# Modulated transformer layers: grouped attention, window pooling, convolved gated MLP, final norm

A Trainium2 kernel in raw Bass, and a series of changes to it. Each change is traced through the code, then its result is given.

The kernel runs `DEPTH` layers over prompt and sample tokens held feature-major in `x`, with raw per-engine streams ordered by counting semaphores. In each linear layer SP loads a weight tile, the scalar engine makes its `F32R` high part, the vector engine the remainder, and PE runs three split passes into `lin`. Attention walks `NU` units of block and head: PE computes scores into `lin[i % 2]`, the vector engine takes the row maximum, the scalar engine applies Exp into `prob`, the vector engine normalizes, PE transposes into `pair[2]`, the scalar engine copies that to `prob_t`, and `weigh` accumulates in `pair[3]`. The pool engine handles windowed sums, rotary products, gating and sums of squares. Modulation chunks from 2 on are accumulated in `mod_acc` and reduced by PE into `pair[2]` from column `MODP`, with `s_macc`, `s_mred` and `s_mod` ordering the handover.

## The inputs

The reference program's inputs, by name, type and shape:

~~~text
x_prompt: float32 [1, 128, 1024]
x_sample: float32 [1, 512, 1024]
cache_k: float32 [1, 2, 128, 2, 64]
cache_v: float32 [1, 2, 128, 2, 64]
c: float32 [1, 1024]
c_ctx: float32 [1024]
w_mod: float32 [2, 1024, 6144]
b_mod: float32 [2, 6144]
norm1_g: float32 [2, 1024]
w_in: float32 [2, 1024, 1280]
q_norm_g: float32 [2, 64]
k_norm_g: float32 [2, 64]
w_pool: float32 [2, 4, 128, 128]
pool_scale: float32 [2, 512]
w_out: float32 [2, 1024, 1024]
norm2_g: float32 [2, 1024]
w_up: float32 [2, 1024, 5632]
conv_w: float32 [2, 3, 5632]
conv_b: float32 [2, 5632]
w_down: float32 [2, 2816, 1024]
final_norm_g: float32 [1024]
~~~

## The kernel

This version passes the check below. Parts that the changes do not touch are left out, as marked.

~~~python
from contextlib import ExitStack
import numpy as np
import concourse.bass as bass
from concourse import mybir
F32 = mybir.dt.float32
F32R = mybir.dt.float32r
ALU = mybir.AluOpType
ACT = mybir.ActivationFunctionType
AX_X = mybir.AxisListType.X
P = 128
HALF = P // 2
EPS = 1e-6
GRID_W = 64
ROPE_THETA = 10000.0
WINDOWS = (2, 4, 8, 16)
PAD = max(WINDOWS) // 2
def ds(start, size):
    return bass.ds(start, size)
def shape_constants(n_prompt, n_sample, head_dim):
    ident = np.eye(P, dtype=np.float32)
    block = np.kron(np.eye(P // head_dim), np.ones((head_dim, head_dim))).astype(np.float32)
    ones = np.ones((P, P), np.float32)
# ... lines 23 to 39 left out
def build(nc, x_prompt, x_sample, cache_k, cache_v, c, c_ctx, w_mod, b_mod, norm1_g, w_in,
          q_norm_g, k_norm_g, w_pool, pool_scale, w_out, norm2_g, w_up, conv_w, conv_b,
          w_down, final_norm_g, consts, y_prompt, y_sample, new_k, new_v):
    DEPTH, D, IN_WIDTH = w_in.shape
    TP, TS = x_prompt.shape[1], x_sample.shape[1]
    T = TP + TS
    HALF_T = T // 2
    PAST = cache_k.shape[2]
    HD = cache_k.shape[4]
    KV = cache_k.shape[3] * HD
    NPOOL = w_pool.shape[1]
    AW = D - NPOOL * P
    NH = AW // HD
    GRP = NH // cache_k.shape[3]
    FF = w_down.shape[1]
    NK = D // P
    NT = T // P
    NQ = AW // P
    NF = FF // P
    NG = 2
    FG = NF // NG
    N_MOD = 6
    SCALE = float(HD) ** -0.5
    assert TP == P and TS % P == 0 and KV == P and PAST == P and NF % NG == 0 and HALF_T % 2 == 0
    SEG = ((0, 0, TP), (1, TP, T))
    N_IN, N_OUT = IN_WIDTH // P, NK
    PER_GROUP = 2 * FG + NK
    PER_LAYER = N_IN + N_OUT + NG * PER_GROUP
    IN_U, IN_K, IN_V, IN_Q = 0, NPOOL, NPOOL + 1, NPOOL + 2
    IN_COLUMN = [AW + 2 * KV + P * g for g in range(NPOOL)] + [AW, AW + KV] + [P * t for t in range(NQ)]
    NE = 1 + NQ
    E_TILE = [IN_K] + [IN_Q + t for t in range(NQ)]
    def tile_in(L):
        return L * PER_LAYER
    def tile_out(L):
        return tile_in(L) + N_IN
    def tile_up(L, g):
        return tile_out(L) + N_OUT + g * PER_GROUP
    def tile_down(L, g):
        return tile_up(L, g) + 2 * FG
    BLOCKS = [1, 0] + list(range(2, NT))
    UNITS = [(b, h) for b in BLOCKS for h in range(NH)]
    NU = len(UNITS)
    with ExitStack() as ctx:
        def sb(name, shape, dt=F32, at=ctx):
            return at.enter_context(nc.sbuf_tensor(name, shape, dt))
        def sem(name):
            return ctx.enter_context(nc.semaphore(name))
# ... lines 88 to 96 left out
        cos, sin = (cst[:, 3 * P + i * TS:3 * P + (i + 1) * TS] for i in range(2))
        edge = cst[:, 3 * P + 2 * TS:n_const].rearrange("p (g s e c) -> p g s e c", g=NPOOL, s=2, e=2)
        vec = sb("vec", [P, DEPTH, 3, P])
        mod = sb("mod", [P, DEPTH, N_MOD, 2, NK])
        gain = sb("gain", [P, DEPTH, 2, 2, NK])
        cond = sb("cond", [P, 2, NK])
        eps = sb("eps", [P, 1])
        wp = sb("wp", [P, NPOOL, P])
        past = sb("past", [P, 2, P])
        val = sb("val", [P, NT, P])
        k_out = sb("k_out", [P, P])
        sq = sb("sq", [P, 2, T])
        prob = sq
        ssum = sb("ssum", [P, T])
        rstd = sb("rstd", [P, T])
        v_feat = rstd
        small = sb("small", [P, 2, 4])
        rtok = sb("rtok", [P, NT])
        with ExitStack() as inputs:
            in_hi = sb("in_hi", [P, NK, T], F32R, at=inputs)
            in_lo = sb("in_lo", [P, NK, T], F32R, at=inputs)
            with ExitStack() as own:
                xin = sb("xin", [P, NT, D], at=own)
                rows = sb("rows", [P, DEPTH, 3, P], at=own)
                cond_rows = sb("cond_rows", [2 * NK, P], at=own)
                N_FIRST = 6
                w_first = sb("w_first", [P, N_FIRST, 2 * D], at=own)
            with ExitStack() as own:
                norm_t = sb("norm_t", [P, 2, T], at=own)
            with ExitStack() as own:
# ... lines 127 to 134 left out
                U_P, U_S = PAD, TP + 2 * PAD
                U_W = U_S + TS + PAD
# ... lines 137 to 146 left out
        pair = [ctx.enter_context(nc.psum_tensor(f"pair{i}", [P, 2 * 512], F32)) for i in range(4)]
        LIN0 = 512 - HALF_T
        lin = [pair[i][:, LIN0:LIN0 + T] for i in range(4)]
        MODP = 832
        V_BMOD, V_CONVB, V_N1, V_N2, V_PS, V_QG, V_KG = (0, 0), (0, 48), (0, 92), (0, 100), (0, 108), (0, 112), (0, 113)
        V_TAP = ((1, 0), (1, NF * 2), (2, 0))
        V_FIN = (2, 44)
        N_ROWS = (114, 88, 52)
        assert 2 * NF == 44 and NK == 8
        def v(L, place, i, n=1):
            return vec[:, L, place[0], ds(place[1] + i, n)]
# ... lines 158 to 192 left out
        def unit(C, k):
            return (C - 2) * NK + k
        def mlp_chunks(L, g):
            first = L * N_MOD + 5 + 3 * g
            return [C if C < DEPTH * N_MOD else None for C in range(first, first + 3)]
        def o_bank(pos):
            return pair[3][:, (pos % 2) * 512:(pos % 2) * 512 + NQ * P].rearrange("p (t c) -> p t c", t=NQ)
        def e_of(n):
            return E_TILE.index(n) if n in E_TILE else None
        def upd_out(L):
            return L * (1 + NG) * NK
        def upd_down(L, g):
            return upd_out(L) + (1 + g) * NK
        @block.sync
        def _(sp):
            def load_w(n, s, src, nk):
                if not isinstance(n, int) or n >= 2:
                    sp.wait_ge(s_wlo, n - 1)
                sp.dma_start(w_raw[:, s, 0:nk, :], src).then_inc(s_raw[s], 16)
            def load_mod(C, k, s):
                if C is None:
                    return
                if not isinstance(k, int) or unit(C, k) >= 2:
                    sp.wait_ge(s_macc, 2 * k + (2 * unit(C, 0) - 2))
                L, ch = C // N_MOD, C % N_MOD
                sp.dma_start(mod_raw[:, s, :], w_mod[L, ds(k * P, P), ch * D:(ch + 1) * D]).then_inc(s_mraw[s], 16)
            def load_first(k):
                if k >= N_FIRST:
                    sp.wait_ge(s_mfirst, k - N_FIRST + 1)
                sp.dma_start(w_first[:, k % N_FIRST, :], w_mod[0, k * P:(k + 1) * P, 0:2 * D]).then_inc(s_first[k], 16)
            def load_in(L, n):
                load_w(tile_in(L) + n, n % 2, w_in_v[L][:, :, IN_COLUMN[n]:IN_COLUMN[n] + P], NK)
            def load_out(L, m):
                load_w(tile_out(L) + m, m % 2, w_out_v[L][:, :, m * P:(m + 1) * P], NK)
            sp.dma_start(ident, consts[:, 0:P]).then_inc(s_const0, 16)
            for i, src in enumerate((c_ctx, c.rearrange("a d -> (a d)"))):
                sp.dma_start(cond_rows[i * NK:(i + 1) * NK, :], src.rearrange("(r c) -> r c", c=P)).then_inc(s_crow, 16)
            for src, at, n, t in ((b_mod, 0, 48, 0), (conv_b, 48, 44, 0), (norm1_g, 92, NK, 0), (norm2_g, 100, NK, 0),
                                  (pool_scale, 108, NPOOL, 0)):
                sp.dma_start(rows[at:at + n, :, t, :], src.rearrange("l (r c) -> r l c", c=P)).then_inc(s_rows, 16)
            for src, at in ((q_norm_g, 112), (k_norm_g, 113)):
                for i in range(2):
                    sp.dma_start(rows[at:at + 1, :, 0, i * HD:(i + 1) * HD],
                                 src.rearrange("l (r c) -> r l c", r=1)).then_inc(s_rows, 16)
            for tap, (t, at) in enumerate(V_TAP):
                sp.dma_start(rows[at:at + 2 * NF, :, t, :],
                             conv_w[:, tap, :].rearrange("l (r c) -> r l c", c=P)).then_inc(s_rows, 16)
            for L in range(DEPTH):
                sp.dma_start(rows[44:44 + NK, L, 2, :], final_norm_g.rearrange("(r c) -> r c", c=P)).then_inc(s_rows, 16)
            for k in range(4):
                load_first(k)
            sp.dma_start(xin[:, 0, :], x_prompt[0]).then_inc(s_x, 16)
            sp.dma_start(xin[:, 1:NT, :], x_sample[0].rearrange("(t p) d -> p t d", p=P)).then_inc(s_x, 16)
            sp.dma_start(cst[:, P:n_const], consts[:, P:n_const]).then_inc(s_const, 16)
            for k in range(4, NK):
                load_first(k)
            for n in range(4):
                load_in(0, n)
            for s in range(2):
                load_mod(2, s, s)
            for L in range(DEPTH):
                if L > 0:
                    sp.wait_ge(s_o, L * NU)
                sp.dma_start(past[:, 0, :], cache_k[0, L].rearrange("t h d -> t (h d)")).then_inc(s_past, 16)
                sp.dma_start(past[:, 1, :], cache_v[0, L].rearrange("t h d -> t (h d)")).then_inc(s_past, 16)
                sp.dma_start(wp[:, :, :], w_pool[L].rearrange("g c d -> c g d")).then_inc(s_wp, 16)
                units_at = {0: (2, 3), 1: (4, 5), 2: (6,), 3: (7,)} if L == 0 else {}
                for n in range(N_IN):
# ... lines 261 to 273 left out
                def load_up(j, L=L, g=0):
                    for s in range(2):
                        load_w(tile_up(L, g) + 2 * j + s, s,
                               w_up_v[L][:, :, ds(s * FF + (g * FG + j) * P, P)], NK)
                def load_down(i, L, g):
                    for s in range(2):
                        load_w(tile_down(L, g) + 2 * i + s, s,
                               w_down_v[L][:, g * FG:(g + 1) * FG, ds((2 * i + s) * P, P)], FG)
# ... lines 282 to 290 left out
                for g in range(NG):
                    A, B, C = mlp_chunks(L, g)
# ... lines 293 to 323 left out
            for b in range(NT):
                sp.wait_ge(s_yn, b + 1)
                dst = y_prompt[0] if b == 0 else y_sample[0, (b - 1) * P:b * P, :]
                sp.dma_start(dst, yout[:, b, :]).then_inc(s_out, 16)
            sp.wait_ge(s_out, 16 * (NT + 2 * DEPTH))
        @block.gpsimd
        def _(pool):
            pool.memset(eps[:, :], EPS).then_inc(s_eps, 1)
            def clear_sum(i):
                if i > 0:
                    pool.wait_ge(s_stat, i)
                pool.memset(ssum[:, :], 0.0).then_inc(s_ss0, 1)
            def add_squares(i, base, m):
                if isinstance(m, int) and m == 0:
                    pool.wait_ge(s_ss0, i + 1)
                else:
                    pool.wait_ge(s_ss, base + m)
                pool.wait_ge(s_sq, base + m + 1)
                pool.tensor_tensor(ssum[:, :], ssum[:, :], sq_slot(m), ALU.add).then_inc(s_ss, 1)
            def sq_slot(m):
                return sq[:, m % 2, :]
            clear_sum(0)
            for m in range(NK):
                add_squares(0, 0, m)
            for L in range(DEPTH):
                if L > 0:
                    pool.wait_ge(s_lin, tile_in(L))
                else:
                    pool.wait_ge(s_mfirst, NK)
                    pool.wait_ge(s_xe, NK)
                    pool.wait_ge(s_vec, DEPTH)
                for at in (0, U_P + TP, U_S + TS):
                    pool.memset(u[:, :, at:at + PAD], 0.0).then_inc(s_upad, 1)
                done = L * sum(range(1, NPOOL + 1))
                pool.wait_ge(s_upad, 3 * (L + 1))
                if L == 0:
                    pool.wait_ge(s_const, 16)
                for g in range(NPOOL):
                    pool.wait_ge(s_u, 2 * (L * NPOOL + g + 1))
                    src, lo, hi = u[:, g, :], 0, U_W
                    for r in range(g + 1):
# ... lines 365 to 376 left out
                    for s, (at, n) in enumerate(((U_P, TP), (U_S, TS))):
                        for e_, a0 in enumerate((at, at + n - PAD)):
                            pool.tensor_tensor(src[:, a0:a0 + PAD], src[:, a0:a0 + PAD], edge[:, g, s, e_, :],
                                               ALU.mult).then_inc(s_tree, 1)
                for e in range(NE):
                    E = L * NE + e
# ... lines 383 to 385 left out
                    pool.wait_ge(s_shuf, E + 1)
                    pool.tensor_tensor(rope[:, 1, :], rope[:, 0, :], sin, ALU.mult).then_inc(s_rp, 1)
                    pool.tensor_tensor(tgt, tgt, cos, ALU.mult).then_inc(s_rp, 1)
                    pool.wait_ge(s_rp, 2 * E + 2)
                    pool.tensor_tensor(tgt, tgt, rope[:, 1, :], ALU.add).then_inc(s_qk, 1)
# ... lines 391 to 394 left out
                for g in range(NG):
                    def gate(j, L=L, g=g):
                        n = (L * NG + g) * FG + j
                        pool.wait_ge(s_silu, n + 1)
                        pool.wait_ge(s_tap, 8 * n + 8)
                        pool.tensor_tensor(silu_a[:, :], silu_a[:, :], conv[:, 1, :], ALU.mult).then_inc(s_act, 1)
                        pool.wait_ge(s_act, n + 1)
                        pool.tensor_copy(act_hi[:, j, :], silu_a[:, :]).then_inc(s_ahi, 1)
                        pool.wait_ge(s_ahi, n + 1)
                        pool.tensor_tensor(act_lo[:, j, :], silu_a[:, :], act_hi[:, j, :].bitcast(F32),
                                           ALU.subtract).then_inc(s_alo, 1)
# ... lines 406 to 412 left out
        def _(act_e):
            def hi(n, s, nk):
                act_e.wait_ge(s_raw[s], 16 * slot_loads(n, s))
                if not isinstance(n, int) or n >= 2:
                    act_e.wait_ge(s_lin, n - 1)
                act_e.activation(w_hi[:, s, 0:nk, :], w_raw[:, s, 0:nk, :], ACT.Copy).then_inc(s_whi, 1)
            def slot_loads(n, s):
                return n // 2 + 1 if isinstance(n, int) else (n - s) // 2 + 1
            def hi_at(base, i, s, nk):
                act_e.wait_ge(s_raw[s], 16 * (i + (base // 2 + 1)))
                act_e.wait_ge(s_lin, 2 * i + (base + s - 1))
                act_e.activation(w_hi[:, s, 0:nk, :], w_raw[:, s, 0:nk, :], ACT.Copy).then_inc(s_whi, 1)
            def squares(count, upd, m):
                act_e.wait_ge(s_xupd, upd)
                if not isinstance(count, int) or count >= 2:
                    act_e.wait_ge(s_ss, count - 1)
                act_e.activation(sq[:, m % 2, :], x[:, m, :], ACT.Square).then_inc(s_sq, 1)
# ... lines 430 to 458 left out
            for L in range(DEPTH):
                act_e.wait_ge(s_mod, L * N_MOD + 2)
                norm(2 * L, L, 0)
                def q_std(e):
                    E = L * NE + e
                    act_e.wait_ge(s_qst, E + 1)
                    if e >= 2:
                        act_e.wait_ge(s_qn, E - 1)
                    act_e.activation(qk_rstd[:, e % 2, :], lin[3], ACT.Sqrt, bias=eps[:, :],
                                     scale=1.0 / HD).then_inc(s_qsd, 1)
                def q_hi(e):
                    act_e.wait_ge(s_qk, L * NE + e + 1)
                    for i in range(2):
                        a = i * HALF
                        act_e.activation(q_st[a:a + HALF, 2 * (e - 1) + i, :], qk[a:a + HALF, e % 3, :],
                                         ACT.Copy).then_inc(s_qs_hi, 1)
                for n in range(N_IN):
                    N = tile_in(L) + n
                    act_e.wait_ge(s_lin, N + 1)
                    e = e_of(n)
                    if e is not None:
                        E = L * NE + e
                        if e >= 2:
                            act_e.wait_ge(s_qst, E - 1)
                        else:
                            act_e.wait_ge(s_ss, (2 * L + 1) * NK)
                        act_e.activation(sq[:, E % 2, :], lin[n % 2], ACT.Square).then_inc(s_qsq, 1)
                        if e == 3:
                            act_e.wait_ge(s_qn, E - 2)
                        elif e > 3:
                            act_e.wait_ge(s_qs, 2 * (L * NQ + e - 3))
                        act_e.activation(qk[:, e % 3, :], lin[n % 2], ACT.Copy).then_inc(s_free, 1)
                    elif n == IN_V:
                        act_e.activation(v_feat[:, :], lin[n % 2], ACT.Copy).then_inc(s_free, 1)
                    hi(N + 2, n % 2, NK)
                    if n > 0 and e_of(n - 1) is not None:
                        q_std(e_of(n - 1))
                    if n == IN_Q + 1:
                        act_e.wait_ge(s_vt, L + 1)
                        if L > 0:
                            act_e.wait_ge(s_out, 16 * 2 * L)
                            act_e.wait_ge(s_o, L * NU)
                        act_e.activation(val[:, :, :], pair[2][:, 0:T].rearrange("p (t c) -> p t c", t=NT),
                                         ACT.Copy).then_inc(s_val, 1)
                        act_e.activation(keys[:, TP:TP + PAST], pair[2][:, T:T + P], ACT.Copy).then_inc(s_pk, 1)
                        act_e.wait_ge(s_val, L + 1)
                        act_e.dma_start(new_v[0, L].rearrange("t h d -> t (h d)"), val[:, 0, :]).then_inc(s_out, 16)
                        act_e.wait_ge(s_qk, L * NE + 1)
                        act_e.wait_ge(s_pk, L + 1)
                        for g in range(KV // HD):
                            for a in (g * HALF, (1 - g) * HALF):
                                act_e.activation(k_hi[a:a + HALF, g, :], keys[g * HALF:(g + 1) * HALF, :],
                                                 ACT.Copy).then_inc(s_ks_hi, 1)
                    if n == IN_Q + 2:
                        act_e.wait_ge(s_kt, L + 1)
                        act_e.activation(k_out[:, :], pair[2][:, T:T + P], ACT.Copy).then_inc(s_kout, 1)
                        act_e.wait_ge(s_kout, L + 1)
                        act_e.dma_start(new_k[0, L].rearrange("t h d -> t (h d)"), k_out[:, :]).then_inc(s_out, 16)
                        q_hi(1)
                    if n == IN_Q + 3:
                        q_hi(2)
                for g in range(NPOOL):
                    act_e.wait_ge(s_pm, L * NPOOL + g + 1)
                    act_e.activation(in_hi[:, NQ + g, :], lin[g % 2], ACT.Copy,
                                     scale=v(L, V_PS, g)).then_inc(s_phi, 1)
                    if g == 1:
                        q_std(NQ)
                q_hi(3)
                for i in range(NU + 2):
                    if i < NU:
                        un = L * NU + i
                        b, h = UNITS[i]
                        nkeys = P if b == 0 else T
                        if i == 2:
                            q_hi(NQ)
                        act_e.wait_ge(s_neg, un + 1)
                        if i >= 2:
                            act_e.wait_ge(s_pt, un - 1)
                        act_e.activation(prob[:, i % 2, 0:nkeys], lin[i % 2][:, 0:nkeys], ACT.Exp,
                                         bias=small[:, i % 2, 0:1], scale=SCALE,
                                         accum_out=small[:, i % 2, 1:2]).then_inc(s_exp, 1)
                    if 1 <= i <= NU:
                        un = L * NU + i - 1
                        nkeys = P if UNITS[i - 1][0] == 0 else T
                        act_e.wait_ge(s_pt, un + 1)
                        if i - 1 >= 2:
                            act_e.wait_ge(s_o, un - 1)
                        act_e.activation(prob_t[:, (i - 1) % 2, 0:nkeys], pair[2][:, 0:nkeys],
                                         ACT.Copy).then_inc(s_pte, 1)
                    if i >= 2 and (i - 1) % NH == 0:
                        pos = (i - 1) // NH - 1
                        b = BLOCKS[pos]
                        act_e.wait_ge(s_o, L * NU + (pos + 1) * NH)
                        act_e.activation(in_hi[:, 0:NQ, b * P:(b + 1) * P], o_bank(pos), ACT.Copy).then_inc(s_ohi, 1)
                up = tile_up(L, 0)
                out = tile_out(L)
                for m in range(N_OUT):
                    N = out + m
                    act_e.wait_ge(s_lin, N + 1)
                    hi(N + 2, m % 2, NK)
                    squares((2 * L + 1) * NK + m, upd_out(L) + m + 1, m)
                norm(2 * L + 1, L, 1)
                act_e.preload_act_table(ACT.Silu)
                for g in range(NG):
                    def up_iter(j, nxt, nk, L=L, g=g):
                        n = (L * NG + g) * FG + j
                        base = tile_up(L, g)
                        for s in range(2):
# ... lines 567 to 572 left out
                            act_e.activation(conv[:, s, :], lin[s], ACT.Identity, bias=v(L, V_CONVB, s * NF + g * FG + j),
                                             scale=v(L, V_TAP[1], s * NF + g * FG + j)).then_inc(s_ctr, 1)
                            if isinstance(nxt, int):
                                hi(nxt + s, s, nk)
# ... lines 577 to 588 left out
                    for m in range(NK):
                        N = down + m
# ... lines 591 to 593 left out
                        if g == NG - 1:
                            squares((2 * L + 2) * NK + m, upd_down(L, g) + m + 1, m)
                            if L == DEPTH - 1:
                                if m >= 2:
                                    act_e.wait_ge(s_yt, m - 1)
                                act_e.activation(yf[:, m % 2, :], x[:, m, :], ACT.Copy,
                                                 scale=v(0, V_FIN, m)).then_inc(s_y, 1)
            act_e.wait_ge(s_stat, 2 * DEPTH + 1)
            act_e.activation(rtok[:, :], pair[0][:, 0:NT], ACT.Sqrt, bias=eps[:, :], scale=1.0 / D).then_inc(s_sd, 1)
        @block.vector
        def _(dve):
            def y_copy(m):
                dve.wait_ge(s_yt, m + 1)
                dve.tensor_copy(yout[:, :, m * P:(m + 1) * P],
                                pair[2 + m % 2][:, 0:T].rearrange("p (t c) -> p t c", t=NT)).then_inc(s_ye, 1)
            def o_low(L, pos):
                b = BLOCKS[pos]
                dve.wait_ge(s_ohi, L * NT + pos + 1)
                dve.tensor_tensor(in_lo[:, 0:NQ, b * P:(b + 1) * P], o_bank(pos),
                                  in_hi[:, 0:NQ, b * P:(b + 1) * P].bitcast(F32), ALU.subtract).then_inc(s_olo, 1)
            def lo(n, s, nk):
                dve.wait_ge(s_whi, n + 1)
                dve.tensor_tensor(w_lo[:, s, 0:nk, :], w_raw[:, s, 0:nk, :], w_hi[:, s, 0:nk, :].bitcast(F32),
                                  ALU.subtract).then_inc(s_wlo, 1)
            def mod_unit(C, k, s):
                if C is None:
                    return
                half = k // 2 if isinstance(k, int) else (k - s) // 2
                mod_unit_at(C, k, s, half, isinstance(k, int) and k == 0)
# ... lines 623 to 679 left out
            def residual(N, s, L, ch, m):
                dve.wait_ge(s_lin, N + 1)
                for ci, a, b in SEG:
                    ins = dve.scalar_tensor_tensor(out=x[:, m, a:b], in0=lin[s][:, a:b],
                                                   scalar=mod[:, L, ch, ci, m:m + 1], in1=x[:, m, a:b],
                                                   op0=ALU.mult, op1=ALU.add)
                ins.then_inc(s_xupd, 1)
# ... lines 687 to 691 left out
            for L in range(DEPTH):
                norm(2 * L, L, 0)
                def q_norm(e):
                    E = L * NE + e
# ... lines 696 to 709 left out
                def q_low(e):
                    for i in range(2):
                        a, o = i * HALF, (1 - i) * HALF
                        dve.wait_ge(s_qs_hi, 2 * (L * NQ + e - 1) + i + 1)
                        dve.tensor_tensor(q_st[o:o + HALF, 2 * (e - 1) + i, :], qk[a:a + HALF, e % 3, :],
                                          q_st[a:a + HALF, 2 * (e - 1) + i, :].bitcast(F32),
                                          ALU.subtract).then_inc(s_qs, 1)
                def window_end(g):
                    dve.wait_ge(s_tree, 4 * (L * NPOOL + g + 1))
                    for at, n in ((U_P, TP), (U_S, TS)):
                        ins = dve.scalar_tensor_tensor(out=u[:, g, at:at + n], in0=tree[:, g % 2, at:at + n],
                                                       scalar=1.0 / WINDOWS[g], in1=u[:, g, at:at + n],
                                                       op0=ALU.mult, op1=ALU.subtract)
                    ins.then_inc(s_pooled, 1)
                def pool_low(g):
                    dve.wait_ge(s_phi, L * NPOOL + g + 1)
                    dve.scalar_tensor_tensor(out=in_lo[:, NQ + g, :], in0=lin[g % 2], scalar=v(L, V_PS, g),
                                             in1=in_hi[:, NQ + g, :].bitcast(F32), op0=ALU.mult,
                                             op1=ALU.subtract).then_inc(s_plo, 1)
                units_at = {0: (0, 1), 1: (2, 3), 2: (4,), 3: (5,), 4: (6,), 5: (7,)} if L == 0 else {}
                for n in range(N_IN):
                    N = tile_in(L) + n
                    dve.wait_ge(s_lin, N + 1)
                    if n < NPOOL:
                        if n == 0:
                            dve.wait_ge(s_upad, 3 * (L + 1))
                        dve.tensor_copy(u[:, n, U_P:U_P + TP], lin[n % 2][:, 0:TP]).then_inc(s_u, 1)
                        dve.tensor_copy(u[:, n, U_S:U_S + TS], lin[n % 2][:, TP:T]).then_inc(s_u, 1)
                    lo(N + 2, n % 2, NK)
                    if e_of(n - 1) is not None:
# ... lines 740 to 753 left out
                for g in range(NPOOL):
                    pool_low(g)
                    if g == 1:
                        q_norm(NQ)
                q_low(3)
                if L == 0:
                    mod_finish(2)
                for i in range(NU + 1):
                    if i < NU:
                        un = L * NU + i
                        nkeys = P if UNITS[i][0] == 0 else T
                        dve.wait_ge(s_s, un + 1)
                        dve.tensor_reduce(small[:, i % 2, 3:4], lin[i % 2][:, 0:nkeys], AX_X, ALU.max).then_inc(s_max, 1)
                        dve.wait_ge(s_max, un + 1)
                        if i >= 2:
                            dve.wait_ge(s_exp, un - 1)
                        dve.tensor_scalar(small[:, i % 2, 0:1], small[:, i % 2, 3:4], -SCALE, None,
                                          ALU.mult).then_inc(s_neg, 1)
                    if i > 0:
                        un = L * NU + i - 1
                        nkeys = P if UNITS[i - 1][0] == 0 else T
                        dve.wait_ge(s_exp, un + 1)
                        dve.reciprocal(small[:, (i - 1) % 2, 2:3], small[:, (i - 1) % 2, 1:2]).then_inc(s_rec, 1)
                        dve.wait_ge(s_rec, un + 1)
                        dve.tensor_scalar(prob[:, (i - 1) % 2, 0:nkeys], prob[:, (i - 1) % 2, 0:nkeys],
                                          small[:, (i - 1) % 2, 2:3], None, ALU.mult).then_inc(s_prob, 1)
                    if i == 2:
                        q_low(NQ)
                    if i >= 3 and (i - 2) % NH == 0:
                        o_low(L, (i - 2) // NH - 1)
                    if L == 0 and i >= 4 and i % 4 == 0 and i < 4 + 4 * NK:
                        mod_unit(3, i // 4 - 1, (i // 4 - 1) % 2)
                o_low(L, NT - 1)
                for m in range(N_OUT):
                    N = tile_out(L) + m
                    if m == 0:
                        dve.wait_ge(s_mod, L * N_MOD + 3)
                    residual(N, m % 2, L, 2, m)
                    lo(N + 2, m % 2, NK)
                    if L == 0 and m == 1:
                        mod_finish(3)
                    if L == 0 and 1 <= m <= 4:
# ... lines 796 to 800 left out
                for g in range(NG):
                    base = tile_up(L, g)
                    A, B, C = mlp_chunks(L, g)
                    def up_iter(j, nxt, nk, chunk=None, j0=0, L=L, g=g, base=base):
                        n = (L * NG + g) * FG + j
                        for s in range(2):
                            dve.wait_ge(s_ctr, 2 * n + s + 1)
                            tap = 4 * (2 * n + s)
                            for r, (t, sh) in enumerate(((0, -1), (2, 1))):
                                for ci, a, b in SEG:
# ... lines 811 to 813 left out
                                    ins = dve.scalar_tensor_tensor(
                                        out=conv[:, s, d0:d1], in0=lin[s][:, d0 + sh:d1 + sh],
                                        scalar=v(L, V_TAP[t], s * NF + g * FG + j), in1=conv[:, s, d0:d1],
                                        op0=ALU.mult, op1=ALU.add).then_inc(s_tap, 1)
                            if isinstance(nxt, int):
                                lo(nxt + s, s, nk)
# ... lines 820 to 854 left out
        def _(pe):
            def split_matmul(dst, s, k, rhs_hi, rhs_lo, kk, first, last):
                passes = ((w_hi, rhs_hi), (w_hi, rhs_lo), (w_lo, rhs_hi))
                for r, (w, rhs) in enumerate(passes):
                    for hf in range(2):
                        a = hf * HALF_T
                        ins = pe.matmul(dst[:, a:a + HALF_T], w[:, s, k, :], rhs[:, kk, a:a + HALF_T],
                                        start=first and r == 0, stop=last and r == 2)
                return ins
            def linear(n, s, nk, rhs_hi, rhs_lo, wait_k=None):
                pe.wait_ge(s_wlo, n + 1)
                for k in range(nk):
                    if wait_k is not None:
                        wait_k(k)
                    ins = split_matmul(lin[s], s, k, rhs_hi, rhs_lo, k, k == 0, k == nk - 1)
                ins.then_inc(s_lin, 1)
            def linear_pair(n, nk, rhs_hi, rhs_lo, wait_k=None, order=None):
                pe.wait_ge(s_wlo, n + 2)
                order = list(order or range(nk))
                for r, k in enumerate(order):
                    if wait_k is not None:
                        wait_k(k)
                    for s in range(2):
                        ins = split_matmul(lin[s], s, k, rhs_hi, rhs_lo, k, r == 0, r == nk - 1)
                        if r == nk - 1:
                            ins.then_inc(s_lin, 1)
            def stat(i):
                pe.wait_ge(s_ss, (i + 1) * NK)
                if i % 2 == 1:
                    pe.wait_ge(s_olo, (i // 2 + 1) * NT)
                for hf in range(2):
                    a = hf * HALF_T
                    ins = pe.matmul(lin[3][:, a:a + HALF_T], ones, ssum[:, a:a + HALF_T], start=True, stop=True)
                ins.then_inc(s_stat, 1)
            def mod_reduce(C):
                if C is None:
                    return
                pe.wait_ge(s_macc, 2 * unit(C, NK))
                pe.wait_ge(s_mod, C)
                for r in range(2 * NK):
                    ins = pe.matmul(pair[2][:, MODP + r:MODP + r + P], mod_acc[:, r // NK, (r % NK) * P:(r % NK + 1) * P],
                                    ones, start=True, stop=True)
                ins.then_inc(s_mred, 1)
            def y_transpose(m):
                pe.wait_ge(s_y, m + 1)
                if m >= 2:
                    pe.wait_ge(s_ye, m - 1)
                for b in range(NT):
                    ins = pe.transpose(pair[2 + m % 2][:, b * P:(b + 1) * P], yf[:, m % 2, b * P:(b + 1) * P], ident)
                ins.then_inc(s_yt, 1)
            def h_wait(i):
                return lambda k: pe.wait_ge(s_h, 2 * (i * NK + k + 1))
            def mod_first(k):
                pe.wait_ge(s_first[k], 16)
                rhs = cond[:, :, k:k + 1].to_broadcast([P, 2, HALF])
                for j in range(2 * NK):
                    a = j % NK * P
                    ins = pe.matmul(pair[j // NK][:, a:a + P].rearrange("p (i r) -> p i r", i=2),
                                    w_first[:, k % N_FIRST, j * P:(j + 1) * P], rhs,
                                    start=k == 0 and j % 4 == 0, stop=k == NK - 1, skip_group_check=True)
                ins.then_inc(s_mfirst, 1)
            pe.wait_ge(s_const0, 16)
            pe.wait_ge(s_crow, 16 * 2)
            pe.transpose(pair[2][:, 0:2 * NK], cond_rows[:, :], ident[0:2 * NK, 0:2 * NK]).then_inc(s_vec_t, 1)
            pe.wait_ge(s_cond, 1)
            N_ROW_DMAS = 5 + 4 + 3 + DEPTH
            pe.wait_ge(s_rows, 16 * N_ROW_DMAS)
            for L in range(DEPTH):
                if L > 0:
# ... lines 924 to 928 left out
            for k in range(4):
                mod_first(k)
            pe.wait_ge(s_x, 32)
            pe.wait_ge(s_vec, DEPTH)
            for k in range(NK):
                if k >= 2:
                    pe.wait_ge(s_xe, k - 1)
                for b in range(NT):
                    ins = pe.transpose(pair[2 + k % 2][:, b * P:(b + 1) * P], xin[:, b, k * P:(k + 1) * P], ident)
                ins.then_inc(s_xt, 1)
            for k in range(4, NK):
                mod_first(k)
            pe.wait_ge(s_const, 16)
            pe.wait_ge(s_xe, NK)
            stat(0)
            def q_stat(E):
                pe.wait_ge(s_qsq, E + 1)
                if E % NE > 0:
                    pe.wait_ge(s_qsd, E)
                for hf in range(2):
                    a = hf * HALF_T
                    ins = pe.matmul(lin[3][:, a:a + HALF_T], head_ones, sq[:, E % 2, a:a + HALF_T], start=True, stop=True)
                ins.then_inc(s_qst, 1)
            for L in range(DEPTH):
                if L == 0:
# ... lines 954 to 957 left out
                for n in range(2, N_IN):
# ... lines 959 to 967 left out
                    if n == IN_Q:
                        pe.wait_ge(s_free, L * (N_IN - NPOOL) + IN_V - IN_K + 1)
                        pe.wait_ge(s_past, 32 * (L + 1))
                        for b in range(NT):
                            pe.transpose(pair[2][:, b * P:(b + 1) * P], v_feat[:, b * P:(b + 1) * P], ident)
                        pe.transpose(pair[2][:, T:T + P], past[:, 0, :], ident).then_inc(s_vt, 1)
                    if n == IN_Q + 2:
                        pe.wait_ge(s_pk, L + 1)
                        pe.wait_ge(s_qn, L * NE + 1)
                        pe.transpose(pair[2][:, T:T + P], keys[:, 0:P], ident).then_inc(s_kt, 1)
                pe.wait_ge(s_wp, 16 * (L + 1))
                for g in range(NPOOL):
# ... lines 980 to 994 left out
                def scores(i):
                    b, h = UNITS[i]
                    un = L * NU + i
                    if i < 2:
                        pe.wait_ge(s_plo, L * NPOOL + NPOOL - 1 + i)
                        pe.wait_ge(s_ks, 4 * (L + 1))
                    else:
                        pe.wait_ge(s_exp, un - 1)
                    pe.wait_ge(s_qs, 2 * L * NQ + h + 1)
                    runs = ((0, 0, 2 * P),) if b == 0 else tuple((TP + hf * HALF_T, hf * HALF_T, HALF_T) for hf in range(2))
                    for kc, oc, n in runs:
                        for r, kk in enumerate((k_hi, k_lo)):
                            ins = pe.matmul(lin[i % 2][:, oc:oc + n], q_st[:, h, b * P:(b + 1) * P],
                                            kk[:, h // GRP, kc:kc + n], start=r == 0, stop=r == 1)
                    ins.then_inc(s_s, 1)
                def transpose_prob(i):
                    un = L * NU + i
                    pe.wait_ge(s_prob, un + 1)
                    if i > 0:
                        pe.wait_ge(s_pte, un)
                    else:
                        pe.wait_ge(s_val, L + 1)
                        pe.wait_ge(s_kout, L + 1)
                    for kt in range(1 if UNITS[i][0] == 0 else NT):
                        ins = pe.transpose(pair[2][:, kt * P:(kt + 1) * P], prob[:, i % 2, kt * P:(kt + 1) * P], ident)
                    ins.then_inc(s_pt, 1)
                def weigh(i):
                    b, h = UNITS[i]
                    pos = i // NH
                    un = L * NU + i
                    a = (h % 2) * HALF
                    g = h // GRP
                    pe.wait_ge(s_pte, un + 1)
                    if h == 0:
                        if pos >= 2:
                            pe.wait_ge(s_olo, L * NT + pos - 1)
                        if pos == 0:
                            pe.wait_ge(s_qsd, (L + 1) * NE)
                    dst = pair[3][a:a + HALF, (pos % 2) * 512 + h // 2 * P:(pos % 2) * 512 + (h // 2 + 1) * P]
                    nkt = 1 if b == 0 else NT
                    for kt in range(nkt):
                        vv = val[:, 0, g * HD:(g + 1) * HD] if b == 0 else \
                            past[:, 1, g * HD:(g + 1) * HD] if kt == 0 else val[:, kt, g * HD:(g + 1) * HD]
                        ins = pe.matmul(dst, vv, prob_t[:, i % 2, kt * P:(kt + 1) * P], start=kt == 0, stop=kt == nkt - 1)
                    ins.then_inc(s_o, 1)
                scores(0)
                scores(1)
                for i in range(NU):
                    if i + 2 < NU:
                        scores(i + 2)
                    if i > 0:
                        weigh(i - 1)
                    transpose_prob(i)
                weigh(NU - 1)
                for i in range(2):
                    pe.wait_ge(s_exp, (L + 1) * NU - 1 + i)
                def out_wait(k):
                    if k == 0:
                        pe.wait_ge(s_olo, (L + 1) * NT)
                linear_pair(tile_out(L), NK, in_hi, in_lo, out_wait, list(range(NQ, NK)) + list(range(NQ)))
                for m in range(2, N_OUT):
                    if m == 2 and L == 0:
                        mod_reduce(3)
                    pe.wait_ge(s_xupd, upd_out(L) + m - 1)
                    linear(tile_out(L) + m, m % 2, NK, in_hi, in_lo)
                    if m == 5 and L == 0:
                        mod_reduce(4)
                stat(2 * L + 1)
                for g in range(NG):
                    base = tile_up(L, g)
                    A, B, C = mlp_chunks(L, g)
                    def up_iter(j, L=L, g=g, base=base):
                        for s in range(2):
                            pe.wait_ge(s_tap, 8 * j + (8 * (L * NG + g) * FG - 4 + 4 * s))
                            linear(2 * j + (base + s), s, NK, in_hi, in_lo)
                    pe.wait_ge(s_xupd, (upd_out(L) if g == 0 else upd_down(L, g - 1)) + NK)
                    linear_pair(base, NK, in_hi, in_lo, h_wait(2 * L + 1) if g == 0 else None)
                    with pe.Fori(1, 5) as j:
                        up_iter(j)
# ... lines 1074 to 1079 left out
                    def down_iter(i, L=L, g=g, down=down):
                        for s in range(2):
                            pe.wait_ge(s_xupd, upd_down(L, g) + 2 * i + (s - 1))
                            linear(2 * i + (down + s), s, FG, act_hi, act_lo)
# ... lines 1084 to 1104 left out
_INS = ['x_prompt', 'x_sample', 'cache_k', 'cache_v', 'c', 'c_ctx', 'w_mod', 'b_mod', 'norm1_g', 'w_in', 'q_norm_g',
        'k_norm_g', 'w_pool', 'pool_scale', 'w_out', 'norm2_g', 'w_up', 'conv_w', 'conv_b', 'w_down', 'final_norm_g']
def kernel(**inputs):
# ... lines 1108 to 1120 left out
    for name, a in arrays.items():
        args.append(nc.dram_tensor(name, a.shape, _mybir.dt.from_np(a.dtype), kind="ExternalInput").ap())
    outs = [(b, s, d), (db, ds_, d), (b, depth, s, kvh, hd), (b, depth, s, kvh, hd)]
    for i, shape in enumerate(outs):
        args.append(nc.dram_tensor(f"out_{i}_dram", shape, _mybir.dt.float32, kind="ExternalOutput").ap())
# ... lines 1126 to 1129 left out
~~~

## The check

Each version is built for the chip and then run in the instruction-level simulator with its race detector on. The run must end, and the outputs must be finite and agree with the reference within bounds. A version can fail by a data race (a PSUM bank conflict among them), a semaphore race, a deadlock, NaN or inf, wrong values, a read of memory that it has not written, or a refusal by the build. The simulator fills memory that was never written with NaN and refuses most reads of bytes that still belong to an earlier tile.

## Change 1, to the kernel above

~~~diff
--- before.py
+++ after.py
@@ -106,11 +106,11 @@
         val = sb("val", [P, NT, P])
         k_out = sb("k_out", [P, P])
         sq = sb("sq", [P, 2, T])
-        prob = sq
         ssum = sb("ssum", [P, T])
         rstd = sb("rstd", [P, T])
         v_feat = rstd
-        small = sb("small", [P, 2, 4])
+        prob = [sq[:, 0, :], sq[:, 1, :], rstd[:, :]]
+        small = sb("small", [P, 3, 4])
         rtok = sb("rtok", [P, NT])
         with ExitStack() as inputs:
             in_hi = sb("in_hi", [P, NK, T], F32R, at=inputs)
@@ -524,29 +524,27 @@
                     if g == 1:
                         q_std(NQ)
                 q_hi(3)
-                for i in range(NU + 2):
+                for i in range(NU + 3):
                     if i < NU:
                         un = L * NU + i
-                        b, h = UNITS[i]
-                        nkeys = P if b == 0 else T
+                        nkeys = P if UNITS[i][0] == 0 else T
                         if i == 2:
                             q_hi(NQ)
                         act_e.wait_ge(s_neg, un + 1)
-                        if i >= 2:
-                            act_e.wait_ge(s_pt, un - 1)
-                        act_e.activation(prob[:, i % 2, 0:nkeys], lin[i % 2][:, 0:nkeys], ACT.Exp,
-                                         bias=small[:, i % 2, 0:1], scale=SCALE,
-                                         accum_out=small[:, i % 2, 1:2]).then_inc(s_exp, 1)
-                    if 1 <= i <= NU:
-                        un = L * NU + i - 1
-                        nkeys = P if UNITS[i - 1][0] == 0 else T
-                        act_e.wait_ge(s_pt, un + 1)
-                        if i - 1 >= 2:
-                            act_e.wait_ge(s_o, un - 1)
-                        act_e.activation(prob_t[:, (i - 1) % 2, 0:nkeys], pair[2][:, 0:nkeys],
-                                         ACT.Copy).then_inc(s_pte, 1)
-                    if i >= 2 and (i - 1) % NH == 0:
-                        pos = (i - 1) // NH - 1
+                        if i >= 3:
+                            act_e.wait_ge(s_pt, un - 2)
+                        act_e.activation(prob[i % 3][:, 0:nkeys], lin[i % 2][:, 0:nkeys], ACT.Exp,
+                                         bias=small[:, i % 3, 0:1], scale=SCALE,
+                                         accum_out=small[:, i % 3, 1:2]).then_inc(s_exp, 1)
+                    if 2 <= i < NU + 2:
+                        j = i - 2
+                        nkeys = P if UNITS[j][0] == 0 else T
+                        act_e.wait_ge(s_pt, L * NU + j + 1)
+                        if j >= 2:
+                            act_e.wait_ge(s_o, L * NU + j - 1)
+                        act_e.activation(prob_t[:, j % 2, 0:nkeys], pair[2][:, 0:nkeys], ACT.Copy).then_inc(s_pte, 1)
+                    if i >= 3 and (i - 2) % NH == 0:
+                        pos = (i - 2) // NH - 1
                         b = BLOCKS[pos]
                         act_e.wait_ge(s_o, L * NU + (pos + 1) * NH)
                         act_e.activation(in_hi[:, 0:NQ, b * P:(b + 1) * P], o_bank(pos), ACT.Copy).then_inc(s_ohi, 1)
@@ -763,24 +761,24 @@
                         un = L * NU + i
                         nkeys = P if UNITS[i][0] == 0 else T
                         dve.wait_ge(s_s, un + 1)
-                        dve.tensor_reduce(small[:, i % 2, 3:4], lin[i % 2][:, 0:nkeys], AX_X, ALU.max).then_inc(s_max, 1)
+                        dve.tensor_reduce(small[:, i % 3, 3:4], lin[i % 2][:, 0:nkeys], AX_X, ALU.max).then_inc(s_max, 1)
                         dve.wait_ge(s_max, un + 1)
-                        if i >= 2:
-                            dve.wait_ge(s_exp, un - 1)
-                        dve.tensor_scalar(small[:, i % 2, 0:1], small[:, i % 2, 3:4], -SCALE, None,
+                        if i >= 3:
+                            dve.wait_ge(s_exp, un - 2)
+                        dve.tensor_scalar(small[:, i % 3, 0:1], small[:, i % 3, 3:4], -SCALE, None,
                                           ALU.mult).then_inc(s_neg, 1)
                     if i > 0:
-                        un = L * NU + i - 1
+                        un, j = L * NU + i - 1, (i - 1) % 3
                         nkeys = P if UNITS[i - 1][0] == 0 else T
                         dve.wait_ge(s_exp, un + 1)
-                        dve.reciprocal(small[:, (i - 1) % 2, 2:3], small[:, (i - 1) % 2, 1:2]).then_inc(s_rec, 1)
+                        dve.reciprocal(small[:, j, 2:3], small[:, j, 1:2]).then_inc(s_rec, 1)
                         dve.wait_ge(s_rec, un + 1)
-                        dve.tensor_scalar(prob[:, (i - 1) % 2, 0:nkeys], prob[:, (i - 1) % 2, 0:nkeys],
-                                          small[:, (i - 1) % 2, 2:3], None, ALU.mult).then_inc(s_prob, 1)
+                        dve.tensor_scalar(prob[j][:, 0:nkeys], prob[j][:, 0:nkeys],
+                                          small[:, j, 2:3], None, ALU.mult).then_inc(s_prob, 1)
                     if i == 2:
                         q_low(NQ)
-                    if i >= 3 and (i - 2) % NH == 0:
-                        o_low(L, (i - 2) // NH - 1)
+                    if i >= 4 and (i - 3) % NH == 0:
+                        o_low(L, (i - 3) // NH - 1)
                     if L == 0 and i >= 4 and i % 4 == 0 and i < 4 + 4 * NK:
                         mod_unit(3, i // 4 - 1, (i // 4 - 1) % 2)
                 o_low(L, NT - 1)
@@ -1016,7 +1014,7 @@
                         pe.wait_ge(s_val, L + 1)
                         pe.wait_ge(s_kout, L + 1)
                     for kt in range(1 if UNITS[i][0] == 0 else NT):
-                        ins = pe.transpose(pair[2][:, kt * P:(kt + 1) * P], prob[:, i % 2, kt * P:(kt + 1) * P], ident)
+                        ins = pe.transpose(pair[2][:, kt * P:(kt + 1) * P], prob[i % 3][:, kt * P:(kt + 1) * P], ident)
                     ins.then_inc(s_pt, 1)
                 def weigh(i):
                     b, h = UNITS[i]
~~~

The attention loop gets three slots for `prob` and `small`, the third `prob` slot being `rstd`, and the scalar engine copies out transposed probabilities one iteration later. Two things are to be checked: whether `rstd` has no pending reader or writer, as `v_feat` or in `norm`, while it holds probabilities, and whether the shifted waits on `s_pt`, `s_exp`, `s_o` and `s_ohi` protect each slot without a cycle.

`v_feat` is `rstd`: the scalar engine writes it at `IN_V`, PE transposes it at `n == IN_Q` and raises `s_vt`. The scalar engine passes `act_e.wait_ge(s_vt, L + 1)` before its attention loop, so unit 2's Exp into `rstd` follows that read. Exp also waits on `s_neg`, which the vector engine raises after its own `norm(2 * L, L, 0)`. The scalar `norm(2 * L + 1, L, 1)` comes after copy-out `NU - 1`, which waits until `s_pt` counts every transpose of the layer.

Exp i waits for `s_pt` at `un - 2`, the transpose of unit i-3, last reader of `prob[i % 3]`. The vector wait on `s_exp` at `un - 2` is Exp i-3, last reader of `small[:, i % 3, 0:1]`. Copy-out i-2 needs transpose i-2, behind `scores(i)`, which needs Exp i-2, and `weigh(i - 3)`, which needs copy-out i-3 of the previous scalar iteration. Its `s_o` wait asks for `weigh(i - 4)`. The `o_bank` copies fall at i = 10, 18 up to `NU + 2`, one iteration before the matching `o_low`, except that the last `o_low` comes after the vector loop, so no wait closes a circle.

Verdict: it passes the check.

Result: the version passed the check.

## Change 2, on top of change 1

~~~diff
--- before.py
+++ after.py
@@ -239,6 +239,9 @@
                              conv_w[:, tap, :].rearrange("l (r c) -> r l c", c=P)).then_inc(s_rows, 16)
             for L in range(DEPTH):
                 sp.dma_start(rows[44:44 + NK, L, 2, :], final_norm_g.rearrange("(r c) -> r c", c=P)).then_inc(s_rows, 16)
+                if L > 0:
+                    for src, at in ((c_ctx, 52), (c.rearrange("a d -> (a d)"), 60)):
+                        sp.dma_start(rows[at:at + NK, L, 2, :], src.rearrange("(r c) -> r c", c=P)).then_inc(s_rows, 16)
             for k in range(4):
                 load_first(k)
             sp.dma_start(xin[:, 0, :], x_prompt[0]).then_inc(s_x, 16)
@@ -349,7 +352,6 @@
                 if L > 0:
                     pool.wait_ge(s_lin, tile_in(L))
                 else:
-                    pool.wait_ge(s_mfirst, NK)
                     pool.wait_ge(s_xe, NK)
                     pool.wait_ge(s_vec, DEPTH)
                 for at in (0, U_P + TP, U_S + TS):
@@ -1037,13 +1039,13 @@
                     ins.then_inc(s_o, 1)
                 scores(0)
                 scores(1)
-                for i in range(NU):
+                for i in range(NU + 2):
                     if i + 2 < NU:
                         scores(i + 2)
-                    if i > 0:
-                        weigh(i - 1)
-                    transpose_prob(i)
-                weigh(NU - 1)
+                    if i >= 2:
+                        weigh(i - 2)
+                    if 1 <= i <= NU:
+                        transpose_prob(i - 1)
                 for i in range(2):
                     pe.wait_ge(s_exp, (L + 1) * NU - 1 + i)
                 def out_wait(k):
~~~

Extra loads of `c_ctx` and `c` into `rows` are added on `s_rows`, the pool's wait on `s_mfirst` is dropped, and PE runs `weigh` and `transpose_prob` one iteration later. Two things are to be checked: whether the wait for `16 * N_ROW_DMAS` still implies that every row read has landed, and whether the memsets of `u` touch no bytes that `mod_first` may still read.

`N_ROW_DMAS = 5 + 4 + 3 + DEPTH` counts five loads from the first list, four of the norm gains, three taps and `DEPTH` of `final_norm_g`. Sixteen times that was the full total of `s_rows`, so PE's wait meant that every load had landed. The diff adds two DMAs on `s_rows` for each layer above 0 and leaves `N_ROW_DMAS` alone: with two layers, sixteen DMAs feed a wait sized for fourteen.

The Trainium skill's DMA page states that a DMA's engines finish independently and that completion is not FIFO per issuing engine. The new `c_ctx` and `c` loads can supply up to 32 counts while a tap or a `final_norm_g` load is still landing. The wait can thus be met by different sets of increments, and on a chip PE may go on with stale `rows`.

At the second place the pool keeps `s_xe` and `s_vec`. PE issues `mod_first(4)` to `mod_first(7)` after its x transposes, so `s_xe` does not cover their reads of `w_first`. If `u` shares bytes with `w_first`, this is a second weakness, but PE reaches the `s_rows` wait before any `mod_first`.

Verdict: it fails with a semaphore race.

Result: the version failed with a semaphore race.

~~~text
SemaphoreRace: PE (I-5988) waits for semaphore $101 rows_loaded >= 224, which can be met by SP (I-55) (incremented it to 16), SP (I-56) (incremented it to 32), SP (I-57) (incremented it to 48), SP (I-58) (incremented it to 64), SP (I-59) (incremented it to 80), SP (I-60) (incremented it to 96), SP (I-61) (incremented it to 112), SP (I-62) (incremented it to 128), SP (I-63) (incremented it to 144), SP (I-64) (incremented it to 160), SP (I-65) (incremented it to 176), SP (I-66) (incremented it to 192), SP (I-67) (incremented it to 208), SP (I-68) (incremented it to 224) and also by SP (I-57) (incremented it to 48), SP (I-58) (incremented it to 64), SP (I-59) (incremented it to 80), SP (I-60) (incremented it to 96), SP (I-61) (incremented it to 112), SP (I-62) (incremented it to 128), SP (I-63) (incremented it to 144), SP (I-64) (incremented it to 160), SP (I-65) (incremented it to 176), SP (I-66) (incremented it to 192), SP (I-67) (incremented it to 208), SP (I-68) (incremented it to 224), SP (I-69) (incremented it to 240), SP (I-70) (incremented it to 256): on hardware the wait may pass after either.
~~~

## Change 3, on top of change 1

~~~diff
--- before.py
+++ after.py
@@ -1037,13 +1037,13 @@
                     ins.then_inc(s_o, 1)
                 scores(0)
                 scores(1)
-                for i in range(NU):
+                for i in range(NU + 2):
                     if i + 2 < NU:
                         scores(i + 2)
-                    if i > 0:
-                        weigh(i - 1)
-                    transpose_prob(i)
-                weigh(NU - 1)
+                    if i >= 2:
+                        weigh(i - 2)
+                    if 1 <= i <= NU:
+                        transpose_prob(i - 1)
                 for i in range(2):
                     pe.wait_ge(s_exp, (L + 1) * NU - 1 + i)
                 def out_wait(k):
~~~

PE issues `weigh(i - 2)` and `transpose_prob(i - 1)` after `scores(i + 2)`, in a loop of `NU + 2` iterations, with the other engines unchanged. Two things are to be checked: whether the scalar engine's waits on `s_pt` and `s_o` are always met by PE work that does not itself wait on later scalar work, and whether each unit's `transpose_prob` and `weigh` is issued exactly once, in order.

PE iteration i issues `scores(i + 2)`, needing Exp i; `weigh(i - 2)`, needing copy-out i-2; and `transpose_prob(i - 1)`, needing scaling i-1 and copy-out i-2. Scalar iteration i issues Exp i, then copy-out i-2. Exp i waits on `s_pt` for transpose i-3, in PE iteration i-2, which needs Exp i-2 and copy-out i-4. Copy-out i-2 waits for transpose i-2, in PE iteration i-1, which needs Exp i-1 and copy-out i-3, both from scalar iteration i-1. Its `s_o` wait asks for `weigh(i - 4)`, in PE iteration i-2. The `o_bank` copy asks for `weigh(i - 3)`, which PE issues before transpose i-2. All these waits look to earlier scalar iterations.

The guard `1 <= i <= NU` gives transposes 0 to `NU - 1`, and `i >= 2` in `range(NU + 2)` gives `weigh` 0 to `NU - 1`, each once and ascending, so the thresholds on `s_pt` and `s_o` still name the same units. `weigh(NU - 1)` in PE iteration `NU + 1` completes the `s_o` count that the scalar engine's last `o_bank` copy, at i = `NU + 2`, waits for. `o_low(L, NT - 1)` follows it and releases `out_wait`.

Verdict: it passes the check.

Result: the version passed the check.
